# A change to a kernel

A Trainium2 kernel in raw Bass. Each change is traced through the code before it is run; then its result is given, and at the end why.

## The inputs

From the reference program:

~~~python
D_MODEL = 1024
BATCH = 1
SEQ = 128
DEPTH = 1
DEC_BATCH = 1
DEC_SEQ = 512
PAST_LEN = 128
GRID_W = 64
EPS = 1e-6
HY_CH = 512
HY_SHORT = 3
HY_EMB = 33
HY_FILT_HID = 64
HY_MIN_DECAY = math.log(1e-2) / 1.5
HY_MAX_DECAY = math.log(1e-2) / 0.3
GLA_HEADS = 4
GLA_DK = 64
GLA_DV = 128
GLA_KEY = GLA_HEADS * GLA_DK
GLA_VAL = GLA_HEADS * GLA_DV
GLA_RANK = 16
GLA_GATE_NORM = 16.0
GLA_CHUNK = 64
MIX_W = HY_CH + GLA_VAL
IN_COLS = 3 * HY_CH + 2 * GLA_KEY + 2 * GLA_VAL + 2 * GLA_RANK
PEER_HEADS = 8
PEER_NKEYS = 128
PEER_EXPERTS = PEER_NKEYS * PEER_NKEYS
PEER_DQ = 256
PEER_TOPK = 16
PEER_BLOCK = 128
kernel_name = "hyena_gla_peer_diffusion_step"
~~~

The reference program's inputs, by name, type and shape:

~~~text
x_prompt: float32 [1, 128, 1024]
x_sample: float32 [1, 512, 1024]
state_gla: float32 [1, 1, 2, 4, 64, 128]
c: float32 [1, 1024]
c_ctx: float32 [1024]
w_ada: float32 [1, 1024, 6144]
b_ada: float32 [1, 6144]
norm_pre1: float32 [1, 1024]
norm_post1: float32 [1, 1024]
norm_pre2: float32 [1, 1024]
norm_post2: float32 [1, 1024]
w_in: float32 [1, 1024, 3104]
hy_conv_w: float32 [1, 3, 1536]
hy_conv_b: float32 [1, 1536]
hf_w1: float32 [1, 33, 64]
hf_b1: float32 [1, 64]
hf_w2: float32 [1, 64, 64]
hf_b2: float32 [1, 64]
hf_w3: float32 [1, 64, 1024]
hf_freq: float32 [1, 64]
hy_bias: float32 [1, 512]
gla_w2_f: float32 [1, 16, 256]
gla_b_f: float32 [1, 256]
gla_w2_b: float32 [1, 16, 256]
gla_b_b: float32 [1, 256]
gla_norm: float32 [1, 128]
w_out: float32 [1, 1024, 1024]
peer_wq: float32 [1, 1024, 2048]
peer_keys: float32 [1, 8, 2, 128, 128]
peer_u: float32 [1, 16384, 1024]
peer_v: float32 [1, 16384, 1024]
~~~

## The kernel

This version passes the check below. Parts that the changes do not touch are left out, as marked.

~~~python
import math
from contextlib import ExitStack
import numpy as np
import concourse.bass as bass
from concourse import mybir
ALU = mybir.AluOpType
ACT = mybir.ActivationFunctionType
AX_X = mybir.AxisListType.X
F32 = mybir.dt.float32
F32R = mybir.dt.float32r
U32 = mybir.dt.uint32
U16 = mybir.dt.uint16
BF16 = mybir.dt.bfloat16
P = 128
D = 1024
KD = D // P
LP, LS = 128, 512
T = LP + LS
TH = T // 2
NT = T // P
HY = 512
CT = HY // P
SHORT = 3
ROW = 64
EMB, HID = 33, 64
DK, DV, HEADS = 64, 128, 4
RANK = 16
LRB = 32
LRM = LRB + RANK
GATE_NORM = 16.0
EPS = 1e-6
W_V, W_OG, W_QK, W_LR = 2048, 2560, 1536, 3072
PH, NKEYS, TOPK = 8, 128, 16
HP = 2 * PH
HK = PH * TOPK
NBLK = 128
KiB = 1024
NEG = -3.0e38
C_BADA = 0
# ... lines 40 to 43 left out
C_CW = C_POST2 + KD
C_CB = C_CW + SHORT * 3 * CT
C_HB = C_CB + 3 * CT
C_GB = C_HB + CT
C_ALL = C_GB + 4
NADA = 12
ADA_1, ADA_2 = 4, 10
TD = T - P
NTD = TD // P
TU = NT - 1
TA = TD - P
BLK_A = 52
NB_B = 16
QB = P // 4 // NB_B
TB = 4 * QB
BLK_C = BLK_A + NTD * NB_B
RING = 8
R2 = 4
GSLOT = 4
THALF = P // 2
NHALF = TD // THALF
POOL_FROM = 24
NDOT = 2 * HK
U_LAST = 44
DOTS_B = 2
DOTS_C = 1
GELU_U = U_LAST + 1
TURN_U = U_LAST + 2
TURN_BANK = (BLK_A + TURN_U + 2) % 4
def dots_before(n):
    m = n - BLK_A
    if m <= U_LAST:
        return -(-HK * m // (U_LAST + 1))
    if n <= BLK_C:
        return HK + DOTS_B * (m - U_LAST - 1)
    d = dots_before(BLK_C)
    if n <= NBLK:
        return d + DOTS_C * (n - BLK_C)
    return min(NDOT, d + DOTS_C * (NBLK - BLK_C) + 5 * (n - NBLK) // 3)
def dots_at(n):
    return range(dots_before(n), dots_before(n + 1))
GELU_P = next(n for n in range(NBLK) if dots_before(NBLK + n) == NDOT) + 1
V_FROM = GELU_P + 2
def values_before(n):
    return max(0, -(-HK * (n - V_FROM) // (NBLK - V_FROM)))
def values_at(n):
    return range(values_before(n), values_before(n + 1))
T_EARLY = 4
CAND = [(0, 2, 16), (2, 2, 8), (4, 4, 4), (8, 8, 2)]
NCAND = sum(na * nb for _, na, nb in CAND)
MIX_ORDER = [("mix", 0), ("mix", 1), ("mix", 2), ("turn", 0), ("mix", 3), ("turn", 1), ("mix", 4), ("turn", 2),
             ("turn", 3), ("ada", 10), ("turn", 4), ("ada", 11)]
KD_1 = 2
CG = 32
KV_ORDER = [(0, "f"), (0, "b"), (1, "f"), (4, "b"), (2, "f"), (3, "b"), (3, "f"), (2, "b")]
def seq_of(tile):
    return 0 if tile == 0 else 1
def bass_hybrid_layer(nc, x, cvec, w_ada, w_in, w_out, w_q, cols, hfcols, hf_w1, hf_w2, hf_w3,
                      gla_w2, gnorm, state, keys_t, u_t, u_rows, v_tab, zfeat, decay, tab_fwd, tab_inv, tab_p,
                      masks, ident_d, iota_d, out, out_state):
    a_dram = nc.dram_tensor("gelu_scratch", [P, NBLK, TA], F32, kind="Internal").ap()
    g_dram = nc.dram_tensor("gate_scratch", [NHALF, P, NBLK, THALF], F32, kind="Internal").ap()
    x_dram = nc.dram_tensor("residual_scratch", [T, D], F32, kind="Internal").ap()
    ctx = ExitStack()
    with ctx:
        base = 16 * KiB + 256
        def at(name, kib, shape, dt=F32):
            return nc.alloc_sbuf_tensor_at(name, shape, dt, offset=int(base + kib * KiB))
        def sem(name):
            return ctx.enter_context(nc.semaphore(name))
# ... lines 114 to 147 left out
        o_sb = at("o_sb", 148, [P, NT, 512])
        osq = at("osq", 146, [P, HEADS, DV])
        lr_sb = at("lr_sb", 178, [LRM, T])
        mix_sb = at("mix_sb", 148, [P, NT, D])
        diag = at("diag", 168, [P, 2, 512])
        sq_scr = at("sq_scr", 172, [P, D])
        h2T = at("h2T", 128, [P, KD, T])
        scores = at("scores", 148, [P, NT, HP, NKEYS])
        keysT = at("keysT", 188, [P, HP, NKEYS])
        qbuf = at("qbuf", 28, [P, 2, T])
        qwhi = at("qwhi", 128, [P, 2, KD, 128], F32R)
        qwlo = at("qwlo", 136, [P, 2, KD, 128], F32R)
        srep = at("srep", 201, [P, NKEYS])
        crep = at("crep", 128, [P, NCAND])
        cand = at("cand", 129, [P, PH, NCAND])
        oneh = at("oneh", 132, [P, HK, 16])
        cols_hk = at("cols_hk", 28, [P, 3, TD])
        uraw = at("uraw", 80, [P, 4, KD, 128])
        uhi = at("uhi", 96, [P, 2, KD, 128], F32R)
        ulo = at("ulo", 104, [P, 2, KD, 128], F32R)
        aout = at("aout", 112, [P, 4, TA])
        eA = at("eA", 122, [P, RING, 128])
        eB = at("eB", 126, [P, 2, TB, 128])
        gst = at("gst", 139, [P, 2, 128, 64])
        ugat = at("ugat", 0, [P, GSLOT, D])
        junk = at("junk", 134, [P, D])
        h2row = [at("h2row_u", 36, [P, D]), at("h2row_p", 16, [P, D])]
        h2turn = at("h2turn", 144, [P, D])
        idxs = at("idxs", 118, [P, 2, HK], U32)
        dots = at("dots", 119, [P, 2, HK])
        gate_s = at("gate_s", 120, [P, 2, HK])
        vraw = [at(f"vraw{b}", k, [P, D]) for b, k in enumerate((122, 126, 130, 28))]
        ain = [at(f"ain{b}", k, [P, R2, TA]) for b, k in enumerate((139, 96))]
# ... lines 181 to 184 left out
        vlo = at("vlo", 187, [P, R2, D], F32R)
        vgat = at("vgat", 40, [P, GSLOT, D])
        y0 = at("y0", 56, [P, D])
        x1b = at("x1b", 60, [P, NT, D])
        yout = at("yout", 80, [P, NT, D])
        place = [203 * KiB]
        def small(name, shape, dt=F32):
            n = int(np.prod(shape[1:])) * 4
            t = nc.alloc_sbuf_tensor_at(name, shape, dt, offset=base + place[0])
            place[0] += (n + 31) // 32 * 32
            return t
        ident = small("ident", [P, 128])
        iota = small("iota", [P, 128])
# ... lines 198 to 211 left out
        hbend = at("hbend", 201, [P, 4, NT])
        mask = at("mask", 201.25, [P, 2, 128])
        hfc = at("hfc", 202.25, [HID, 3])
        fw1 = at("fw1", 197, [EMB, HID])
        fw2 = at("fw2", 197.5, [HID, HID])
        modrow = at("modrow", 36, [P, 2, 512])
        zf = at("zf", 60, [EMB, T])
        ft = at("ft", 64, [HID, 2, T])
        gw2 = at("gw2", 183, [LRM, 256])
        gnrow = at("gnrow", 202.5, [P, 128])
        st_out = at("st_out", 196, [P, 2, 2, 128])
        sval = at("sval", 196, [P, NT, HP, 16])
        sidx = at("sidx", 33, [P, NT, HP, 16], U16)
        selw = at("selw", 188, [P, NT, 3, HK])
        work = at("work", 140, [P, 10, HK])
        itopf = at("itopf", 145, [P, HP, 16])
        ps = ctx.enter_context(nc.psum_tensor("ps", [P, 8, 512], F32))
        order = ["fa_p", "fa_s", "ada0", "fb_p", "fb_s", "ada1", "adc0", "ada2"]
        order += [f"fc{t}{d}" for t in range(NT) for d in "fb"]
        order += ["adc1", "ada3", "adc2", "adc3"]
        order += [f"kd{f}{d}" for f in range(KD_1) for d in "cs"]
        order += ["tr1_p0", "tr1_p1"] + [f"tr1_{k}" for k in range(KD)]
        order += [f"kd{f}{d}" for f in range(KD_1, NT) for d in "cs"]
        order += [f"hy{c}{s}" for c in range(3 * CT) for s in "ps"]
        order += [f"v{t}" for t in range(NT)]
        order += [f"zt{t}" for t in range(NT)]
        order += [f"zd{f}{d}" for f in range(NT) for d in "cs"]
        order += ["lrp", "lrs"]
        order += [f"yi{c}{s}" for c in range(CT) for s in "ps"]
        order += [f"qk{c}{s}" for c in range(4) for s in "ps"]
        order += [f"la{j}{s}" for j in range(4) for s in "ps"]
        order += ["ada4", "ada5", "og0", "og1", "adc4", "adc5", "ada6", "ada7", "og2", "og3", "og4", "adc6", "adc7"]
        order += [f"kT{c}" for c in range(NT)]
# ... lines 245 to 253 left out
        order += ["adc10", "adc11"] + [f"h{x}{h}" for x in "up" for h in range(2)]
        for h in range(HP):
            order += [f"q{h}p", f"q{h}s"]
            if h == 0:
                order += [f"gr1{s}{h_}" for s in range(2) for h_ in range(2)]
            else:
                order += [f"sc{h-1}p", f"sc{h-1}s"]
        order += [f"sc{HP-1}p", f"sc{HP-1}s"]
        unit = {u: n for n, u in enumerate(order)}
        assert len(unit) == len(order)
        bank_full = sem("bank_full")
        drained = [sem(f"drained{b}") for b in range(8)]
        def bank(u, a=0, b=512):
            return ps[:, unit[u] % 8, a:b]
        def wait_bank_free(eng, u):
            if unit[u] >= 8:
                eng.wait_ge(drained[unit[u] % 8], unit[u] // 8)
        def wait_unit(eng, u):
            eng.wait_ge(bank_full, unit[u] + 1)
        def drain_of(u):
            return drained[unit[u] % 8]
        def wait_drained(eng, u):
            eng.wait_ge(drained[unit[u] % 8], unit[u] // 8 + 1)
# ... lines 277 to 343 left out
        def last_unit(l):
            kind, i = l
            if kind == "ada":
                return f"ada{i}"
            if kind == "out":
                return f"mx{i // 512}{NT - 1}"
            if kind == "q":
                return f"q{i // P + 3}s"
            return {0: "hy3s", 512: "hy7s", 1024: "hy11s", W_V: f"v{NT - 1}", W_OG: f"og{NT - 1}", W_QK: "qk3s"}[i]
        def wtile(l):
            return wring[:, wslot[l] % 3]
        def wait_w(eng, l):
            eng.wait_ge(w_landed[wslot[l] % 3], 16 * (wslot[l] // 3 + 1))
        scols = slice(LP, T)
        def seq_cols(s):
            return (0, LP) if s == "p" else (LP, T)
# ... lines 360 to 375 left out
        ulo_ready = sem("ulo_ready")
# ... lines 377 to 381 left out
        cl_full = sem("cl_full")
        cl_drained = sem("cl_drained")
# ... lines 384 to 406 left out
        def loop(eng, n, body, *more):
            body(0, True, *more)
            with eng.Fori(1, n) as it:
                body(it, False, *more)
        def y_bank(t):
            return (2 + 2 * t) % 8
        block = ctx.enter_context(nc.Block())
        @block.sync
        def _(sp_):
            def small_load(dst, src, s):
                sp_.dma_start(dst, src).then_inc(s, 16)
# ... lines 418 to 425 left out
            def load_w(l):
                kind, i = l
                n = wslot[l]
                if n >= 3:
                    wait_unit(sp_, last_unit(loads[n - 3]))
                src, c0 = {"ada": (w_ada, 512 * i), "in": (w_in, i), "out": (w_out, i), "q": (w_q, i)}[kind]
                sp_.dma_start(wtile(l), src.rearrange("(k p) n -> p k n", p=P)[:, :, c0:c0 + 512]
                              ).then_inc(w_landed[n % 3], 16)
# ... lines 434 to 469 left out
            def load_u(n, slot):
                sp_.dma_start(uraw[:, slot], u_t[bass.ds(n, 1)].rearrange("o p k e -> p (o k) e")
                              ).then_inc(u_landed[slot], 16)
            def store_a(n, slot):
                sp_.wait_ge(gelu_done, n + 1)
                sp_.dma_start(a_dram[:, bass.ds(n, 1), :].rearrange("p o t -> p (o t)"), aout[:, slot]
                              ).then_inc(a_stored[slot], 16)
# ... lines 477 to 479 left out
            def step_a(it, first):
                for b in range(4):
                    n = it * 4 + b
                    store_a(n, b)
                    sp_.wait_ge(uhi_ready, n + 1)
                    sp_.wait_ge(ulo_ready, n + 1)
                    load_u(n + 4, b)
            loop(sp_, BLK_A // 4, step_a)
            HALF = NB_B // 2
            def store_g(c, half, part_):
                ii = slice(64 * part_, 64 * part_ + 64)
                sp_.dma_start(g_dram[bass.ds(c, 1)].rearrange("o p i t -> (o p) i t")[:, ii], gst[:, half, ii]
                              ).then_inc(g_stored[half], 16)
            def step_b(it, first):
                for b in range(NB_B):
                    n = it * NB_B + b + BLK_A
                    store_a(n, b % 4)
                    sp_.wait_ge(uhi_ready, n + 1)
                    sp_.wait_ge(ulo_ready, n + 1)
                    load_u(n + 4, b % 4)
                    if b == 0 and not first:
# ... lines 501 to 509 left out
            def load_2(n):
                b = n % R2
                if n >= R2:
                    sp_.wait_ge(vhi_ready, n - R2 + 1)
                    sp_.wait_ge(vlo_ready, n - R2 + 1)
                sp_.dma_start(vraw[b][:], v_tab[n * P:(n + 1) * P, :]).then_inc(v_landed[b], 16)
            def load_gates(m):
                if m >= 2:
                    sp_.wait_ge(w_ready, R2 * (m - 1))
                sp_.dma_start(ain[m % 2][:].rearrange("p i t -> p (i t)"),
                              a_dram[:, R2 * m:R2 * (m + 1), :].rearrange("p i t -> p (i t)")).then_inc(a_landed[m % 2], 16)
                if m >= 2:
                    sp_.wait_ge(wlo_ready, R2 * (m - 1))
                sp_.dma_start(gin[m % 2][:].rearrange("p c i t -> p c (i t)"),
                              g_dram[:, :, R2 * m:R2 * (m + 1), :].rearrange("c p i t -> p c (i t)")).then_inc(g_landed[m % 2], 16)
            for n in range(BLK_C, NBLK):
                store_a(n, n % 4)
                if n + 4 < NBLK:
                    sp_.wait_ge(uhi_ready, n + 1)
                    sp_.wait_ge(ulo_ready, n + 1)
                    load_u(n + 4, n % 4)
                if n == BLK_C + 2:
# ... lines 532 to 534 left out
                if n == BLK_C + 6:
                    for b in range(2):
                        sp_.wait_ge(g_stored[b], 32 * NTD)
                    for b in range(4):
                        sp_.wait_ge(a_stored[b], 16 * (BLK_C // 4))
# ... lines 540 to 554 left out
        def _(pe):
            def rows(t):
                return slice(t * P, (t + 1) * P)
            def transposes(u, pieces):
                wait_bank_free(pe, u)
                for j, a in enumerate(pieces):
                    last = pe.transpose(bank(u, j * P, (j + 1) * P), a, ident[:])
                last.then_inc(bank_full, 1)
            def both(up, us, m, pieces, wait=None):
                wait_bank_free(pe, up)
                wait_bank_free(pe, us)
                n = len(pieces)
                for j, (w, ap, as_) in enumerate(pieces):
                    p_ = pe.matmul(bank(up, 0, LP)[0:m], w, ap, start=(j == 0), stop=(j == n - 1))
                    s_ = pe.matmul(bank(us)[0:m], w, as_, start=(j == 0), stop=(j == n - 1))
                    if j == n - 1:
                        p_.then_inc(bank_full, 1)
                s_.then_inc(bank_full, 1)
            def ada(i):
                u = f"ada{i}"
                wait_w(pe, ("ada", i))
                wait_bank_free(pe, u)
                for k in range(KD):
                    g = k % 4
                    last = pe.matmul(bank(u)[CG * g:CG * (g + 1)], cs[:, k, :], wtile(("ada", i))[:, k, :],
                                     start=(k < 4), stop=(k >= KD - 4))
                last.then_inc(bank_full, 1)
            def ada_cols(i):
                u = f"adc{i}"
                pe.wait_ge(modrow_ready, i + 1)
                wait_bank_free(pe, u)
                for c in range(4):
                    last = pe.matmul(bank(u, 2 * c, 2 * c + 2), modrow[:, i % 2, c * P:(c + 1) * P], pick[:], start=True, stop=True)
                last.then_inc(bank_full, 1)
# ... lines 589 to 610 left out
            def spectrum(name, a_c, a_s, f0=0, f1=NT):
                for f in range(f0, f1):
                    for j, (d, a) in enumerate((("c", a_c), ("s", a_s))):
                        u = f"{name}{f}{d}"
                        wait_bank_free(pe, u)
                        if f == 0:
                            last = pe.matmul(bank(u), tabp[:, j], a(0), start=True, stop=True)
                        else:
                            for t in range(4):
                                last = pe.matmul(bank(u), tab[:, t, j, (f - 1) * P:f * P], a(1 + t),
                                                 start=(t == 0), stop=(t == 3))
                        last.then_inc(bank_full, 1)
# ... lines 623 to 640 left out
            def by_token(name, l, tiles=range(NT)):
                wait_w(pe, l)
                for t in tiles:
                    u = f"{name}{t}"
                    wait_bank_free(pe, u)
                    for k in range(KD):
                        last = pe.matmul(bank(u), hT[:, k, rows(t)], wtile(l)[:, k, :], start=(k == 0), stop=(k == KD - 1))
                    last.then_inc(bank_full, 1)
# ... lines 649 to 659 left out
            for c in range(CT):
# ... lines 661 to 663 left out
                pe.matmul(bank(up, 0, LP), Yc[:, 0, cc], tabp[:, 2], start=True, stop=False)
                pe.matmul(bank(up, 0, LP), Yn[:, 0, cc], tabp[:, 3], start=False, stop=True).then_inc(bank_full, 1)
                wait_bank_free(pe, us)
                for f in range(4):
# ... lines 668 to 737 left out
            def gate_rows(g):
                for n in range(4):
                    u = f"gr{g}{n // 2}{n % 2}"
                    pe.wait_ge(diag_ready, 4 * g + n + 1)
                    wait_bank_free(pe, u)
                    pe.matmul(bank(u), ones_m[:], diag[:, n % 2], start=True, stop=True).then_inc(bank_full, 1)
# ... lines 744 to 773 left out
            def key_scores(h):
                wait_drained(pe, f"q{h}p")
                wait_drained(pe, f"q{h}s")
                wait_bank_free(pe, f"sc{h}p")
                pe.matmul(bank(f"sc{h}p", 0, NKEYS), qbuf[:, h % 2, 0:LP], keysT[:, h, :], start=True, stop=True
                          ).then_inc(bank_full, 1)
                wait_bank_free(pe, f"sc{h}s")
                for t in range(1, NT):
                    last = pe.matmul(bank(f"sc{h}s", (t - 1) * NKEYS, t * NKEYS), qbuf[:, h % 2, rows(t)],
                                     keysT[:, h, :], start=True, stop=True)
                last.then_inc(bank_full, 1)
            def three_parts(ua, ub, whi_, wlo_):
                wait_bank_free(pe, ua)
                wait_bank_free(pe, ub)
                for k in range(KD):
                    for j, (w, h) in enumerate(((whi_, h2hi), (whi_, h2lo), (wlo_, h2hi))):
                        st, en = k == 0 and j == 0, k == KD - 1 and j == 2
                        first = pe.matmul(bank(ua, 0, TH), w[:, k, :], h[:, k, 0:TH], start=st, stop=en)
                        last = pe.matmul(bank(ub, 0, TH), w[:, k, :], h[:, k, TH:T], start=st, stop=en)
                first.then_inc(bank_full, 1)
                last.then_inc(bank_full, 1)
# ... lines 795 to 806 left out
            def first_products(n, b, first, beside=None):
                pe.wait_ge(uhi_ready, n + 1)
                pe.wait_ge(ulo_ready, n + 1)
                if not (first and b < 4):
                    pe.wait_ge(gelu_done, n - 3)
# ... lines 812 to 820 left out
            def step_a(it, first):
                for b in range(4):
                    first_products(it * 4 + b, b, first)
            def slots_to_rows(d):
                if d >= NTD:
                    return
                pe.wait_ge(sel_ready, d + 1)
                if d >= 2:
                    pe.wait_ge(cl_drained, d - 1)
                for j in range(3):
                    last = pe.transpose(ps[:, 6 + d % 2, j * P:(j + 1) * P], selw[:, 1 + d, j, :], ident[:])
                last.then_inc(cl_full, 1)
            loop(pe, BLK_A // 4 - 1, step_a)
            for n in range(BLK_A - 4, BLK_A):
                first_products(n, n % 4, False, slots_to_rows if n == BLK_A - 1 else None)
            def step_b(it, first, turn_after=None, take_before=None):
                for b in range(NB_B):
                    def gate_matrix(k):
                        q = 4 * QB * b + k
                        tok = it * P + q
                        quad = q // 4
                        if q % 4 == 0 and not (first and quad < 4):
                            pe.wait_ge(gate_staged, it * 32 + quad - 3)
                        pe.wait_ge(onehot_ready, tok + 1)
                        if k == 0:
                            pe.wait_ge(onehot_j_ready, it * NB_B + b + 1)
                        o_ = ps[:, 4 + quad % 4, (q % 4) * P:(q % 4 + 1) * P]
                        pe.matmul(o_, eB[:, b % 2, k], eA[:, q % RING], start=True, stop=True).then_inc(onehot_used, 1)
# ... lines 849 to 851 left out
                    if b == turn_after:
                        pe.wait_ge(w0_ready, 1)
                        pe.wait_ge(gelu_done, BLK_A + TURN_U - 1)
                        pe.transpose(ps[:, TURN_BANK, 0:P], dots[:, 0, :], ident[:]).then_inc(w_turned, 1)
            loop(pe, NTD - 2, step_b)
            step_b(NTD - 2, False, TURN_U % NB_B)
# ... lines 858 to 860 left out
            def second_ready(n):
                pe.wait_ge(vhi_ready, n + 1)
                pe.wait_ge(whi_ready, n + 1)
                pe.wait_ge(vlo_ready, n + 1)
                pe.wait_ge(wlo_ready, n + 1)
            def second_products(b, t, start, stop):
                for h in range(2):
                    for j, (w, v) in enumerate(((whi, vhi), (whi, vlo), (wlo, vhi))):
                        last = pe.matmul(ps[:, y_bank(t) + h, :], w[:, b, (t - 1) * P:t * P], v[:, b, h * 512:(h + 1) * 512],
                                         start=(start and j == 0), stop=(stop and j == 2))
                return last
            def step_2(it, first):
                for b in range(R2):
                    second_ready(it * R2 + b)
                    for t in range(1, NT):
                        if first and b == 0 and t == 1:
                            pe.wait_ge(gate_staged, TD // 4)
                        if first and b == 0 and t == 3:
                            pe.wait_ge(gelu_done, NBLK)
                        last = second_products(b, t, first and b == 0, False)
                    last.then_inc(s2_used, 1)
# ... lines 882 to 888 left out
        PI = 3.1415925
        MAGIC = 12582912.0
        @block.vector
        def _(dve):
            chain = [0]
            def seq(ins):
                chain[0] += 1
                ins.then_inc(seq_dve, 1)
                dve.wait_ge(seq_dve, chain[0])
            def rsqrt_mean(row, n, width, ms, rt, parts=1):
                v = stat[:, row, 0:n]
                if parts == 2:
                    seq(dve.tensor_tensor(v, v, stat[:, row, n:2 * n], ALU.add))
                dve.tensor_scalar(v, v, 1.0 / width, EPS, ALU.mult, ALU.add).then_inc(ms, 1)
                dve.wait_ge(rt, 1)
                seq(dve.reciprocal(v, v))
# ... lines 905 to 910 left out
            for layer, (name, b) in enumerate((("fa", 0), ("fb", 1))):
# ... lines 912 to 921 left out
                seq(dve.tensor_tensor(ft[:, 0], ft[:, 0], ft[:, 1], ALU.add))
                dve.tensor_scalar(ft[:, 0], ft[:, 0], PI, -PI, ALU.min, ALU.max).then_inc(f_arg, 1)
                dve.wait_ge(f_sin, layer + 1)
            def modulation(i):
                u = f"adc{i}"
                wait_unit(dve, u)
                seq_pair = bank(u, 0, 8).rearrange("p (c s) -> p c s", s=2)
                dve.tensor_tensor(mod[:, 4 * i:4 * i + 4, :], seq_pair,
                                  colv[:, C_BADA + 4 * i:C_BADA + 4 * i + 4].unsqueeze(2).broadcast_to([P, 4, 2]),
                                  ALU.add).then_inc(drain_of(u), 1)
                wait_drained(dve, u)
# ... lines 933 to 952 left out
            def modulated(dst, c, g):
                seq(dve.scalar_tensor_tensor(dst[:], mod[:, c:c + KD, :], 1.0,
                                             colv[:, g:g + KD].unsqueeze(2).broadcast_to([P, KD, 2]), ALU.add, ALU.mult))
# ... lines 956 to 1061 left out
            def er_of(r, j, c):
                return er[r, 2 * j:2 * j + 2, c].unsqueeze(2).broadcast_to([r.stop - r.start, 2, P])
            dve.wait_ge(spd_zero, 1)
            def before_chunk(j, c):
                for h in range(2):
                    r = slice(64 * h, 64 * h + 64)
                    last = dve.tensor_tensor(spd[r, j, c - 1, :, h], s_cur[r, j], er_of(r, j, c), ALU.mult)
                return last
# ... lines 1070 to 1121 left out
            def wait_gate_rows(g):
                for n in range(4):
                    wait_drained(dve, f"gr{g}{n // 2}{n % 2}")
# ... lines 1125 to 1137 left out
            def rsqrt_of(v, ms, rt, n):
                dve.tensor_scalar(v, v, 1.0 / D, EPS, ALU.mult, ALU.add).then_inc(ms, 1)
                dve.wait_ge(rt, n)
                seq(dve.reciprocal(v, v))
            def mixed(t):
                dve.wait_ge(mix_ssq, t + 1)
                v = stat[:, 2, t:t + 1]
                seq(dve.tensor_tensor(v, stat[:, 2, 8 + 2 * t:9 + 2 * t], stat[:, 2, 9 + 2 * t:10 + 2 * t], ALU.add))
                rsqrt_of(v, mix_ms, mix_rt, t + 1)
                seq(dve.scalar_tensor_tensor(mix_sb[:, t], mix_sb[:, t], v, g1row[:, seq_of(t)], ALU.mult, ALU.mult))
                dve.tensor_tensor(x_sb[:, t], x_sb[:, t], mix_sb[:, t], ALU.add).then_inc(x1_ready, 1)
                dve.wait_ge(x1_ssq, t + 1)
                v = stat[:, 3, t:t + 1]
                rsqrt_of(v, x1_ms, x1_rt, t + 1)
                dve.tensor_scalar(mix_sb[:, t], x_sb[:, t], v, None, ALU.mult).then_inc(xn2_ready, 1)
            def turned(t):
                s = seq_of(t)
                for h in range(2):
                    u = f"tr2_{t}{h}"
                    wait_unit(dve, u)
                    for j in range(4):
                        k = 4 * h + j
                        last = dve.tensor_scalar(h2T[:, k, t * P:(t + 1) * P], bank(u, j * P, (j + 1) * P), scale2[:, k, s:s + 1],
                                                 mod[:, 3 * KD + k, s:s + 1], ALU.mult, ALU.add)
                    last.then_inc(drain_of(u), 1)
# ... lines 1163 to 1168 left out
            def best_keys(t, h):
                s_ = scores[:, t, h]
                v_, i_ = sval[:, t, h], sidx[:, t, h]
                seq(dve.max(v_[:, 0:8], s_))
                seq(dve.match_replace(srep[:], v_[:, 0:8], s_, NEG))
                dve.max_index(i_[:, 0:8], v_[:, 0:8], s_)
                seq(dve.max(v_[:, 8:16], srep[:]))
                seq(dve.max_index(i_[:, 8:16], v_[:, 8:16], srep[:]))
            best = work[:, 0]
            pos = work[:, 1].bitcast(U32)
            def best_experts(t):
                val4 = sval[:, t].rearrange("p (h w) k -> p h w k", w=2)
                seq(dve.tensor_copy(itopf[:], sidx[:, t]))
                off = 0
                for a0, na, nb in CAND:
# ... lines 1184 to 1188 left out
                for h in range(PH):
                    c_ = cand[:, h]
                    b0, b1 = best[:, 16 * h:16 * h + 8], best[:, 16 * h + 8:16 * h + 16]
                    seq(dve.max(b0, c_))
                    seq(dve.match_replace(crep[:], b0, c_, NEG))
                    dve.max_index(pos[:, 16 * h:16 * h + 8], b0, c_)
                    seq(dve.max(b1, crep[:]))
                    seq(dve.max_index(pos[:, 16 * h + 8:16 * h + 16], b1, crep[:]))
                bv = best.rearrange("p (h k) -> p h k", k=TOPK)
                seq(dve.tensor_tensor(selw[:, t, 2].rearrange("p (h k) -> p h k", k=TOPK), bv,
                                      bv[:, :, 0:1].broadcast_to([P, PH, TOPK]), ALU.subtract))
                sh = [work[:, 2 + j].bitcast(U32) for j in range(4)]
# ... lines 1201 to 1203 left out
                seq(last)
                seq(dve.scalar_tensor_tensor(ra, sh[1], -2.0, sh[0], ALU.add, ALU.max))
                seq(dve.scalar_tensor_tensor(ra, sh[2], -8.0, ra, ALU.add, ALU.max))
                seq(dve.scalar_tensor_tensor(ra, sh[3], -24.0, ra, ALU.add, ALU.max))
                seq(dve.tensor_scalar(rb, ra, 8.0, 16.0, ALU.mult, ALU.add))
                seq(dve.scalar_tensor_tensor(rb, ra, 16.0, rb, ALU.mult, ALU.min))
                for m, c in ((4.0, 32.0), (2.0, 48.0)):
                    seq(dve.tensor_scalar(tmp, ra, m, c, ALU.mult, ALU.add))
                    seq(dve.tensor_tensor(rb, rb, tmp, ALU.min))
                seq(dve.tensor_tensor(rb, pos, rb, ALU.subtract))
                i4 = itopf[:].rearrange("p (h w) k -> p h w k", w=2)
                for j, rank in enumerate((ra, rb)):
                    seq(dve.tensor_tensor(oneh[:], rank.unsqueeze(2).broadcast_to([P, HK, 16]),
                                          iota[:, 0:16].unsqueeze(1).broadcast_to([P, HK, 16]), ALU.is_equal))
                    o4 = oneh[:].rearrange("p (h k) a -> p h k a", k=TOPK)
                    seq(dve.tensor_tensor(o4, o4, i4[:, :, j, :].unsqueeze(2).broadcast_to([P, PH, TOPK, 16]), ALU.mult))
                    seq(dve.tensor_reduce(selw[:, t, j], oneh[:], AX_X, ALU.add))
            dve.wait_ge(h2lo_ready, NT)
            dve.wait_ge(stored, 16)
            for h in range(HP):
                up, us = f"sc{h}p", f"sc{h}s"
                wait_unit(dve, up)
                dve.tensor_copy(scores[:, 0, h], bank(up, 0, NKEYS)).then_inc(drain_of(up), 1)
                wait_unit(dve, us)
                dve.tensor_copy(scores[:, 1:NT, h], bank(us).rearrange("p (t n) -> p t n", n=NKEYS)).then_inc(drain_of(us), 1)
                wait_drained(dve, up)
                wait_drained(dve, us)
                for t in range(T_EARLY):
                    best_keys(t, h)
            wait_gate_rows(1)
            for t in range(T_EARLY, NT):
                for h in range(HP):
                    best_keys(t, h)
            dve.wait_ge(h2row_ready, 1)
            for x, t in enumerate((TU, 0)):
                best_experts(t)
                seq(dve.scalar_tensor_tensor(work[:, 9], selw[:, t, 0], float(NKEYS), selw[:, t, 1], ALU.mult, ALU.add))
                dve.tensor_copy(idxs[:, x], work[:, 9]).then_inc(idx_ready, 1)
            for t in range(1, TU):
                best_experts(t)
            dve.sem_inc(topk_exp_in, 1)
            dve.wait_ge(topk_exp, 1)
            for t in range(NT):
                ev = selw[:, t, 2].rearrange("p (h k) -> p h k", k=TOPK)
                seq(dve.tensor_reduce(work[:, 2, 0:PH], ev, AX_X, ALU.add))
                seq(dve.reciprocal(work[:, 2, 0:PH], work[:, 2, 0:PH]))
                norm = work[:, 2, 0:PH].unsqueeze(2).broadcast_to([P, PH, TOPK])
                if t == 0:
                    seq(dve.tensor_tensor(gate_s[:, 1].rearrange("p (h k) -> p h k", k=TOPK), ev, norm, ALU.mult))
                elif t == TU:
                    dve.tensor_tensor(gate_s[:, 0].rearrange("p (h k) -> p h k", k=TOPK), ev, norm, ALU.mult).then_inc(sel_ready, 1)
                    dve.wait_ge(sel_ready, t)
                else:
                    dve.tensor_tensor(ev, ev, norm, ALU.mult).then_inc(sel_ready, 1)
                    dve.wait_ge(sel_ready, t)
            for d in range(NTD):
                dd = slice(d * P, (d + 1) * P)
                dve.wait_ge(cl_full, d + 1)
                c3 = cols_hk[:, 0:3, dd]
                dve.tensor_copy(c3, ps[:, 6 + d % 2, 0:3 * P].rearrange("p (j n) -> p j n", j=3)).then_inc(cl_drained, 1)
                dve.wait_ge(cl_drained, d + 1)
            dve.wait_ge(x1_stored, 16)
            dve.wait_ge(ulo_ready, BLK_A + 1)
            def split_u(n, b):
                dve.wait_ge(uhi_ready, n + 1)
                dve.wait_ge(h_full, n - 1)
                dve.tensor_tensor(ulo[:, b % 2], uraw[:, b % 4], uhi[:, b % 2].bitcast(F32), ALU.subtract).then_inc(ulo_ready, 1)
            def dot(g):
                x, k = g // HK, g % HK
                if g:
                    dve.wait_ge(dot_done, g)
                dve.wait_ge(u_gathered[g % GSLOT], 16 * (g // GSLOT + 1))
                dve.tensor_tensor_reduce(junk[:], ugat[:, g % GSLOT], h2row[x][:], 1.0, 0.0, ALU.mult, ALU.add,
                                         dots[:, x, k:k + 1]).then_inc(dot_done, 1)
            def slot_weights(x):
                dve.wait_ge(dots_gelu, x + 1)
                dve.tensor_tensor(dots[:, x], dots[:, x], gate_s[:, x], ALU.mult).then_inc(w0_ready, 1)
            for n in range(BLK_A, BLK_C):
                m = n - BLK_A
                if m == TURN_U + 1:
                    dve.wait_ge(w_turned, 1)
                    dve.tensor_copy(cols_hk[:, 2, TA:TD], ps[:, TURN_BANK, 0:P]).then_inc(w_taken, 1)
                    dve.wait_ge(w_taken, 1)
                for k in range(TB):
                    q = TB * m + k
                    if q >= RING:
                        dve.wait_ge(onehot_used, q + 1 - RING)
                    dve.tensor_scalar(eA[:, q % RING], iota[:], cols_hk[:, 0, q:q + 1], cols_hk[:, 2, q:q + 1],
                                      ALU.is_equal, ALU.mult).then_inc(onehot_ready, 1)
                    if k == 3:
                        split_u(n + 1, n + 1)
                    if k % 3 == 1:
                        for g in dots_at(n)[k // 3:k // 3 + 1]:
                            dot(g)
                if m == TURN_U:
                    slot_weights(0)
            for n in range(BLK_C, NBLK):
                if n + 1 < NBLK:
                    split_u(n + 1, n + 1)
                for g in dots_at(n):
                    dot(g)
            def weight(n):
                s, m = n % R2, n // R2
                if s == 0:
                    dve.wait_ge(a_landed[m % 2], 16 * (m // 2 + 1))
                    dve.wait_ge(g_landed[m % 2], 16 * (m // 2 + 1))
                g_ = gin[m % 2][:, 0:TA // THALF, s]
                dve.tensor_tensor(g_, g_, ain[m % 2][:, s].rearrange("p (c t) -> p c t", t=THALF), ALU.mult).then_inc(w_ready, 1)
            def low_parts(n):
                s = n % R2
                dve.wait_ge(vhi_ready, n + 1)
                dve.tensor_tensor(vlo[:, s], vraw[s][:], vhi[:, s].bitcast(F32), ALU.subtract).then_inc(vlo_ready, 1)
                dve.wait_ge(whi_ready, n + 1)
                dve.tensor_tensor(wlo[:, s].rearrange("p (c t) -> p c t", t=THALF), gin[n // R2 % 2][:, :, s],
                                  whi[:, s].bitcast(F32).rearrange("p (c t) -> p c t", t=THALF), ALU.subtract).then_inc(wlo_ready, 1)
            def add_value(g):
                s = g % GSLOT
                dve.wait_ge(v_gathered[s], 16 * (g // GSLOT + 1))
                if g == 0:
                    dve.wait_ge(w0_ready, 2)
                    dve.tensor_scalar(y0[:], vgat[:, s], dots[:, 1, 0:1], None, ALU.mult).then_inc(v_added, 1)
                else:
                    dve.wait_ge(v_added, g)
                    dve.scalar_tensor_tensor(y0[:], vgat[:, s], dots[:, 1, g:g + 1], y0[:], ALU.mult, ALU.add
                                             ).then_inc(v_added, 1)
# ... lines 1329 to 1339 left out
            def finish(n, t):
                dve.wait_ge(y_ssq, n + 1)
                v = stat[:, 0, t:t + 1]
                rsqrt_of(v, y_ms, y_rt, n + 1)
                y_ = y0[:] if t == 0 else ps[:, y_bank(t):y_bank(t) + 2, :].rearrange("p a e -> p (a e)")
                seq(dve.scalar_tensor_tensor(yout[:, t], y_, v, g2row[:, seq_of(t)], ALU.mult, ALU.mult))
                dve.tensor_tensor(yout[:, t], yout[:, t], x1b[:, t], ALU.add).then_inc(y_fin, 1)
# ... lines 1347 to 1350 left out
        def _(act):
            chain = [0]
            def seq(ins):
                chain[0] += 1
                ins.then_inc(seq_act, 1)
                act.wait_ge(seq_act, chain[0])
            def move(u, dst, src=None, func=ACT.Copy, **kw):
                wait_unit(act, u)
                act.activation(dst, bank(u) if src is None else src, func, **kw).then_inc(drain_of(u), 1)
            def mod_row(i):
                if i >= 2:
                    wait_unit(act, f"adc{i - 2}")
                move(f"ada{i}", modrow[:, i % 2])
                wait_drained(act, f"ada{i}")
                act.sem_inc(modrow_ready, 1)
# ... lines 1366 to 1438 left out
            def gate_rows(g):
                for n in range(4):
                    s, h = n // 2, n % 2
                    move(f"gr{g}{s}{h}", (g1row, g2row)[g][:, s, h * 512:(h + 1) * 512])
# ... lines 1443 to 1459 left out
            def turned(t):
                for h in range(2):
                    wait_drained(act, f"tr2_{t}{h}")
                act.activation(h2hi[:, :, t * P:(t + 1) * P], h2T[:, :, t * P:(t + 1) * P], ACT.Copy).then_inc(h2hi_ready, 1)
# ... lines 1464 to 1474 left out
            def split_q(h):
                l = ("q", 512 * (h // 4))
                if h % 4 == 0:
                    wait_w(act, l)
                if h >= 2:
                    wait_unit(act, f"q{h - 2}s")
                act.activation(qwhi[:, h % 2], wtile(l)[:, :, (h % 4) * P:(h % 4 + 1) * P], ACT.Copy).then_inc(qwhi_ready, 1)
# ... lines 1482 to 1495 left out
            act.activation(h2row[1][:], h2turn[:], ACT.Copy).then_inc(h2row_ready, 1)
            def split_u(n, b, first):
                act.wait_ge(u_landed[b % 4], n_round(n, b))
                if not (first and b < 2):
                    act.wait_ge(h_full, n - 1)
                    act.wait_ge(ulo_ready, n - 1)
                act.activation(uhi[:, b % 2], uraw[:, b % 4], ACT.Copy).then_inc(uhi_ready, 1)
            def n_round(n, b):
                return (n - b % 4) * 4 + 16
            def gelu(n, b, first):
                act.wait_ge(h_full, n + 1)
                if not first:
                    act.wait_ge(a_stored[b % 4], (n - b % 4) * 4)
                act.activation(aout[:, b % 4], ps[:, b % 4, 0:TA], ACT.Gelu_apprx_tanh).then_inc(gelu_done, 1)
            split_u(0, 0, True)
            def pair(n, b, first, first_split):
                split_u(n + 1, b + 1, first_split)
                gelu(n, b, first)
            def stage(it, b, first):
                for quad in range(QB * b, QB * b + QB):
                    act.wait_ge(onehot_used, it * P + 4 * (quad + 1))
                    half, off = quad // 16, (quad % 16) * 4
                    if quad % 16 == 0 and not first:
                        act.wait_ge(g_stored[half], it * 32)
                    act.activation(gst[:, half, :, off:off + 4], ps[:, 4 + quad % 4, :].rearrange("p (q i) -> p i q", q=4),
                                   ACT.Copy).then_inc(gate_staged, 1)
            def slot_keys(m):
                act.wait_ge(cl_drained, m // NB_B + 1)
                if m >= 2:
                    act.wait_ge(onehot_used, TB * (m - 1))
                for k in range(TB):
                    q = TB * m + k
                    last = act.activation(eB[:, m % 2, k], iota[:], ACT.Abs, bias=cols_hk[:, 1, q:q + 1], scale=-1.0)
                seq(last)
                act.activation(eB[:, m % 2], eB[:, m % 2], ACT.Relu, bias=1.0, scale=-1.0).then_inc(onehot_j_ready, 1)
            def slot_gelu(x):
                act.wait_ge(dot_done, HK * (x + 1))
                act.activation(dots[:, x], dots[:, x], ACT.Gelu_apprx_tanh).then_inc(dots_gelu, 1)
            for b in range(4):
                pair(b, b, True, b == 0)
            with act.Fori(1, BLK_A // 4 - 1) as it:
                for b in range(4):
                    pair(it * 4 + b, b, False, False)
            for n in range(BLK_A - 4, BLK_A):
                if n == BLK_A - 2:
                    act.wait_ge(topk_exp_in, 1)
                    act.activation(selw[:, :, 2], selw[:, :, 2], ACT.Exp).then_inc(topk_exp, 1)
                if n == BLK_A - 1:
                    slot_keys(0)
                pair(n, n % 4, False, False)
            def step_b(it, first):
                for b in range(NB_B):
                    n = it * NB_B + b + BLK_A
                    split_u(n + 1, b + 1, False)
                    if n == BLK_A + GELU_U:
                        slot_gelu(0)
                    if n + 1 < BLK_C:
                        slot_keys(n + 1 - BLK_A)
                    stage(it, b, first)
                    gelu(n, b, False)
            for it in range(NTD):
                step_b(it, it == 0)
            def high_v(n):
                s = n % R2
                if n >= R2:
                    act.wait_ge(s2_used, n - R2 + 1)
                act.wait_ge(v_landed[s], 16 * (n // R2 + 1))
                act.activation(vhi[:, s], vraw[s][:], ACT.Copy).then_inc(vhi_ready, 1)
            def high_w(n):
                act.wait_ge(w_ready, n + 1)
                act.activation(whi[:, n % R2].rearrange("p (c t) -> p c t", t=THALF), gin[n // R2 % 2][:, :, n % R2], ACT.Copy
                               ).then_inc(whi_ready, 1)
            for n in range(BLK_C, NBLK):
                if n + 1 < NBLK:
                    split_u(n + 1, (n + 1) % 4, False)
                if n == NBLK - 1:
                    for b in range(R2):
                        high_v(b)
                gelu(n, n % 4, False)
            for n in range(NBLK):
                if n >= R2:
# ... lines 1577 to 1580 left out
            for t in range(NT):
                if t == 0:
                    act.wait_ge(v_added, HK)
                else:
                    act.wait_ge(y_tile, t)
# ... lines 1586 to 1590 left out
        def _(pool):
            pool.memset(w_lr[:], 0.0).then_inc(w_lr_clear, 1)
            wait_unit(pool, f"yi{CT - 1}s")
            pool.memset(spd[:], 0.0).then_inc(spd_zero, 1)
            pool.wait_ge(ld_lr, 16 * 5)
            for t in range(NT):
                wait_drained(pool, f"og{t}")
                o_ = og_sb[:, t].rearrange("p (h e) -> p h e", e=DV)
                pool.tensor_tensor(o_, o_, gnrow[:].unsqueeze(1).broadcast_to([P, HEADS, DV]), ALU.mult).then_inc(gate_ready, 1)
            for t in range(NT):
                tt = slice(t * P, (t + 1) * P)
                pool.wait_ge(h2hi_ready, t + 1)
                pool.tensor_tensor(h2lo[:, :, tt], h2T[:, :, tt], h2hi[:, :, tt].bitcast(F32), ALU.subtract).then_inc(h2lo_ready, 1)
            for h in range(HP):
                l = ("q", 512 * (h // 4))
                pool.wait_ge(qwhi_ready, h + 1)
                if h % 4 == 0:
                    wait_w(pool, l)
                pool.tensor_tensor(qwlo[:, h % 2], wtile(l)[:, :, (h % 4) * P:(h % 4 + 1) * P], qwhi[:, h % 2].bitcast(F32),
                                   ALU.subtract).then_inc(qwlo_ready, 1)
            def split_u(n, b, first):
                pool.wait_ge(uhi_ready, n + 1)
                if not (first and b < 2):
                    pool.wait_ge(h_full, n - 1)
                pool.tensor_tensor(ulo[:, b % 2], uraw[:, b % 4], uhi[:, b % 2].bitcast(F32), ALU.subtract).then_inc(ulo_ready, 1)
            def step_u(it, first):
                for b in range(4):
                    split_u(it * 4 + b, b, first)
            def gather_u(g):
                if g >= GSLOT:
                    pool.wait_ge(dot_done, g - GSLOT + 1)
                pool.indirect_dma_start(out=ugat[:, g % GSLOT], out_offset=None, in_=u_rows,
                                        in_offset=bass.IndirectOffsetOnAxis(ap=idxs[:, g // HK, g % HK:g % HK + 1], axis=0)
                                        ).then_inc(u_gathered[g % GSLOT], 16)
            def gather_v(k):
                if k >= GSLOT:
                    pool.wait_ge(v_added, k - GSLOT + 1)
                pool.indirect_dma_start(out=vgat[:, k % GSLOT], out_offset=None, in_=v_tab,
                                        in_offset=bass.IndirectOffsetOnAxis(ap=idxs[:, 1, k:k + 1], axis=0)
                                        ).then_inc(v_gathered[k % GSLOT], 16)
            step_u(0, True)
            with pool.Fori(1, POOL_FROM // 4) as it:
                step_u(it, False)
            pool.wait_ge(x1_stored, 16)
            pool.wait_ge(idx_ready, 1)
            for b in range(GSLOT):
                split_u(POOL_FROM + b, b, False)
                gather_u(b)
            with pool.Fori(POOL_FROM // 4 + 1, BLK_A // 4) as it:
                step_u(it, False)
            split_u(BLK_A, 0, False)
            pool.wait_ge(idx_ready, 2)
            for g in range(GSLOT, NDOT):
                gather_u(g)
            pool.wait_ge(h_full, NBLK)
            for k in range(GSLOT):
                gather_v(k)
            for k in range(GSLOT, HK):
                gather_v(k)
def shape_constants():
    f32 = np.float32
    dec, feat = [], []
    deltas = np.abs(np.linspace(math.log(1e-2) / 1.5, math.log(1e-2) / 0.3, HY, dtype=f32))
    for L in (LP, LS):
        t = np.linspace(0.0, 1.0, L, dtype=f32)[:, None]
        dec.append(np.exp(-t * deltas[None, :]).astype(f32))
# ... lines 1657 to 1662 left out
    def tables(L):
        ang = np.pi * np.outer(np.arange(L), 2 * np.arange(L) + 1) / (2 * L)
        return np.cos(ang), np.sin(ang)
    C, S = tables(LS)
    fwd = np.stack([C, S], 1).reshape(4, P, 2, LS).transpose(1, 0, 2, 3)
    inv = np.stack([C.T / LS, S.T / LS], 1).reshape(4, P, 2, LS).transpose(1, 0, 2, 3)
    C, S = tables(LP)
# ... lines 1670 to 1672 left out
    c = {"zfeat": np.concatenate(feat, 1), "decay": decay, "tab_fwd": fwd, "tab_inv": inv, "tab_p": tabp,
         "masks": masks, "ident": np.eye(P), "iota": np.broadcast_to(np.arange(P), (P, P))}
    return {k: np.ascontiguousarray(v, dtype=f32) for k, v in c.items()}
def kernel(**inputs):
    import concourse.bacc as _bacc
    from concourse.bass_utils import run_bass_kernel_spmd as _run
    a = {k: np.asarray(v) for k, v in inputs.items()}
    def columns(v):
        return v.reshape(-1, P).T
    cols = [columns(a["b_ada"][0]), columns(a["norm_pre1"][0]), columns(a["norm_pre2"][0]),
            columns(a["norm_post1"][0]), columns(a["norm_post2"][0]),
# ... lines 1684 to 1702 left out
    for name, v in data.items():
        arrays[f"in_{name}"] = np.ascontiguousarray(v)
        args.append(nc.dram_tensor(f"in_{name}", v.shape, F32, kind="ExternalInput").ap())
    outs = [("out_x", [T, D]), ("out_state", [1, 1, 2, HEADS, DK, DV])]
    for name, shape in outs:
        args.append(nc.dram_tensor(name, shape, F32, kind="ExternalOutput").ap())
# ... lines 1709 to 1712 left out
def build(nc, args):
    args[-1] = args[-1].rearrange("b l q h d e -> (b l) q h d e")
    bass_hybrid_layer(nc, *args)
~~~

## The check

Each version is built for the chip and then run in the instruction-level simulator with its race detector on. The run must end, and the outputs must be finite and agree with the reference within bounds. A version can fail by a data race, a semaphore race, a deadlock, NaN or inf, wrong values, a read of memory that it has not written, or a refusal by the build. The simulator fills memory that was never written with NaN and refuses most reads of bytes that still belong to an earlier tile.

## Change 1, to the kernel above

~~~diff
--- before.py
+++ after.py
@@ -65,6 +65,8 @@
 POOL_FROM = 24
 NDOT = 2 * HK
 U_LAST = 44
+N_EARLY = 4
+DOTS_E = 2
 DOTS_B = 2
 DOTS_C = 1
 GELU_U = U_LAST + 1
@@ -72,8 +74,10 @@
 TURN_BANK = (BLK_A + TURN_U + 2) % 4
 def dots_before(n):
     m = n - BLK_A
+    if m <= 0:
+        return DOTS_E * max(0, m + N_EARLY)
     if m <= U_LAST:
-        return -(-HK * m // (U_LAST + 1))
+        return DOTS_E * N_EARLY - (-(HK - DOTS_E * N_EARLY) * m // (U_LAST + 1))
     if n <= BLK_C:
         return HK + DOTS_B * (m - U_LAST - 1)
     d = dots_before(BLK_C)
@@ -160,7 +164,7 @@
         srep = at("srep", 201, [P, NKEYS])
         crep = at("crep", 128, [P, NCAND])
         cand = at("cand", 129, [P, PH, NCAND])
-        oneh = at("oneh", 132, [P, HK, 16])
+        oneh = at("oneh", 132, [P, HK, 16], BF16)
         cols_hk = at("cols_hk", 28, [P, 3, TD])
         uraw = at("uraw", 80, [P, 4, KD, 128])
         uhi = at("uhi", 96, [P, 2, KD, 128], F32R)
@@ -224,7 +228,7 @@
         sidx = at("sidx", 33, [P, NT, HP, 16], U16)
         selw = at("selw", 188, [P, NT, 3, HK])
         work = at("work", 140, [P, 10, HK])
-        itopf = at("itopf", 145, [P, HP, 16])
+        itopf = at("itopf", 145, [P, HP, 16], BF16)
         ps = ctx.enter_context(nc.psum_tensor("ps", [P, 8, 512], F32))
         order = ["fa_p", "fa_s", "ada0", "fb_p", "fb_s", "ada1", "adc0", "ada2"]
         order += [f"fc{t}{d}" for t in range(NT) for d in "fb"]
@@ -1217,7 +1221,9 @@
                                           iota[:, 0:16].unsqueeze(1).broadcast_to([P, HK, 16]), ALU.is_equal))
                     o4 = oneh[:].rearrange("p (h k) a -> p h k a", k=TOPK)
                     seq(dve.tensor_tensor(o4, o4, i4[:, :, j, :].unsqueeze(2).broadcast_to([P, PH, TOPK, 16]), ALU.mult))
-                    seq(dve.tensor_reduce(selw[:, t, j], oneh[:], AX_X, ALU.add))
+                    for w in (8, 4, 2):
+                        seq(dve.tensor_tensor(oneh[:, :, 0:w], oneh[:, :, 0:w], oneh[:, :, w:2 * w], ALU.add))
+                    seq(dve.tensor_tensor(selw[:, t, j], oneh[:, :, 0], oneh[:, :, 1], ALU.add))
             dve.wait_ge(h2lo_ready, NT)
             dve.wait_ge(stored, 16)
             for h in range(HP):
@@ -1256,14 +1262,15 @@
                 else:
                     dve.tensor_tensor(ev, ev, norm, ALU.mult).then_inc(sel_ready, 1)
                     dve.wait_ge(sel_ready, t)
-            for d in range(NTD):
-                dd = slice(d * P, (d + 1) * P)
-                dve.wait_ge(cl_full, d + 1)
-                c3 = cols_hk[:, 0:3, dd]
-                dve.tensor_copy(c3, ps[:, 6 + d % 2, 0:3 * P].rearrange("p (j n) -> p j n", j=3)).then_inc(cl_drained, 1)
-                dve.wait_ge(cl_drained, d + 1)
+            def rows_to_columns():
+                for d in range(NTD):
+                    dd = slice(d * P, (d + 1) * P)
+                    dve.wait_ge(cl_full, d + 1)
+                    c3 = cols_hk[:, 0:3, dd]
+                    dve.tensor_copy(c3, ps[:, 6 + d % 2, 0:3 * P].rearrange("p (j n) -> p j n", j=3)).then_inc(cl_drained, 1)
+                    dve.wait_ge(cl_drained, d + 1)
             dve.wait_ge(x1_stored, 16)
-            dve.wait_ge(ulo_ready, BLK_A + 1)
+            dve.wait_ge(ulo_ready, BLK_A - N_EARLY + 1)
             def split_u(n, b):
                 dve.wait_ge(uhi_ready, n + 1)
                 dve.wait_ge(h_full, n - 1)
@@ -1278,6 +1285,12 @@
             def slot_weights(x):
                 dve.wait_ge(dots_gelu, x + 1)
                 dve.tensor_tensor(dots[:, x], dots[:, x], gate_s[:, x], ALU.mult).then_inc(w0_ready, 1)
+            for n in range(BLK_A - N_EARLY, BLK_A):
+                if n == BLK_A - 1:
+                    rows_to_columns()
+                split_u(n + 1, n + 1)
+                for g in dots_at(n):
+                    dot(g)
             for n in range(BLK_A, BLK_C):
                 m = n - BLK_A
                 if m == TURN_U + 1:
@@ -1533,11 +1546,11 @@
                 act.activation(dots[:, x], dots[:, x], ACT.Gelu_apprx_tanh).then_inc(dots_gelu, 1)
             for b in range(4):
                 pair(b, b, True, b == 0)
-            with act.Fori(1, BLK_A // 4 - 1) as it:
+            with act.Fori(1, BLK_A // 4 - 2) as it:
                 for b in range(4):
                     pair(it * 4 + b, b, False, False)
-            for n in range(BLK_A - 4, BLK_A):
-                if n == BLK_A - 2:
+            for n in range(BLK_A - 8, BLK_A):
+                if n == BLK_A - N_EARLY - 1:
                     act.wait_ge(topk_exp_in, 1)
                     act.activation(selw[:, :, 2], selw[:, :, 2], ACT.Exp).then_inc(topk_exp, 1)
                 if n == BLK_A - 1:
@@ -1636,9 +1649,8 @@
             for b in range(GSLOT):
                 split_u(POOL_FROM + b, b, False)
                 gather_u(b)
-            with pool.Fori(POOL_FROM // 4 + 1, BLK_A // 4) as it:
-                step_u(it, False)
-            split_u(BLK_A, 0, False)
+            for n in range(POOL_FROM + GSLOT, BLK_A - N_EARLY + 1):
+                split_u(n, n, False)
             pool.wait_ge(idx_ready, 2)
             for g in range(GSLOT, NDOT):
                 gather_u(g)
~~~

### Trace

1. Hunks in order.
 - Constants `N_EARLY = 4`, `DOTS_E = 2`.
 - `dots_before` gains a branch for `m <= 0` and a new slope up to `U_LAST`; this indexes `ugat`, `dots`.
 - `oneh` becomes BF16 at 132 KiB.
 - `itopf` becomes BF16 at 145 KiB.
 - The `tensor_reduce` into `selw[:, t, j]` becomes four adds.
 - The `cl_full`/`cl_drained` copy loop becomes `rows_to_columns()`, and the DVE's `ulo_ready` threshold goes from 53 to 49.
 - A new DVE loop covers blocks 48..51, with `split_u`, `dot` and the moved copies.
 - ACT: the dynamic loop is one trip shorter, and the Exp moves from block 50 to block 47.
 - Pool: its splits end at block 48, written statically.

2. Dot schedule. HK = 128, BLK_A = 52, QB = 2, TB = 8, BLK_C = 116. `dots_before(48)` = 0, then 2, 4, 6 for 49, 50, 51, and 8 at 52. For m = 1..44 the value is `8 - ((-120*m) // 45)` = 8 + ceil(120m/45): 11 at m = 1, 14 at m = 2, 126 at m = 44. At m = 45 the next branch gives 128. So `dots_at` is contiguous. Is any dot dropped by `dots_at(n)[k // 3:k // 3 + 1]`? The slots are k = 1, 4, 7, that is three per block, and the step is at most ceil(2.67) = 3. None is lost. Later blocks take two each; `dots_before(116)` is still 166, so GELU_P and V_FROM do not move.

3. BF16 values. `seq(dve.tensor_copy(itopf[:], sidx[:, t]))` writes key indices 0..127, and `oneh` holds 0 or 1. Integers up to 256 fit bf16's eight significant bits. After the product each row of 16 holds at most one nonzero, so the folds 16→8→4→2→1 add one value and zeros, exactly. The last add writes F32 `selw`. In `oneh[:, :, 0:w] + oneh[:, :, w:2 * w]` the output is the same pattern as the first input and disjoint from the second, so in-place overlap is harmless. Each fold is inside `seq`, so the read after write on the DVE, which the Trainium skill's VectorE page says program order does not make safe, is covered by a semaphore. Both inputs start on partition 0; SBUF only; all 16 columns were written by `is_equal`. No reduction instruction accumulates in bf16; these are plain tensor_tensor adds. The smaller tiles fit inside the old ones. The unprinted lines of `best_experts` (candidate sums, shifts) are not guessed at.

4. Ownership of `ulo`. Pool: 0..23 by `step_u`, 24..27 with the gathers, then `range(28, 49)` gives 28..48. DVE: n = 48..51 splits 49..52, and the BLK_A loop continues at 53. Every block is split once. Can increments of `ulo_ready` by two engines cross? The DVE waits for 49 before its first split; only Pool can supply those 49, and Pool makes no more. First DVE split, block 49: `uhi_ready` 50 and `h_full` 48, so PE has finished block 47, the last reader of `ulo[:, 1]`. Block 52: `h_full` 51 frees slot 0 from block 50. `uraw[:, b % 4]` is refilled only after SP sees `ulo_ready` n + 1. The shared semaphore stays ordered.

5. ACT. `Fori(1, 11)` covers blocks 4..43; the static loop covers 44..51. At n = 44 `gelu` waits `a_stored[0]` for 176 = 16·11, matching eleven earlier stores. At n = 47, b + 1 = 4: slot 0 and `n_round` = 48·4 + 16 = 208 = 16·13, the thirteenth load. The counts agree.

6. Does moving the Exp close a cycle? ACT at block 47 waits `topk_exp_in`. The DVE reaches that increment after `best_experts`, which in the printed lines waits on key scores, gate rows and `h2row_ready`, all served before the block loop. Pool at 24 waits `idx_ready`, incremented before that too. After the Exp, `pair(47)` issues `split_u(48)`; Pool splits 48; the DVE passes 49. Had the Exp stayed at block 50, PE would need `ulo` of 49 from a DVE still waiting for it; the move removes that cycle.

7. Blocks 48..51 by hand.
 - DVE n = 48: split 49 needs `uhi_ready` 50, from ACT `pair(48)`, whose split precedes its GELU. Dots 0 and 1 use gathers Pool made at blocks 24..27.
 - n = 49: split 50; dots 2, 3.
 - n = 50: split 51 needs `uhi_ready` 52 from `pair(50)` and `h_full` 50. Dots 4, 5 need Pool gathers, issued after split 48 and `idx_ready` 2; gather 4 waits `dot_done` 1, gather 5 waits 2. Both are already met.
 - n = 51: `rows_to_columns` waits `cl_full` 1.

8. Does `rows_to_columns` meet PE? PE's `first_products(51, ..., slots_to_rows)` needs `ulo_ready` 52, which is split 51 at n = 50, and `gelu_done` 48. Neither needs the column copies. `slots_to_rows` waits `sel_ready` 1..4, all raised earlier, and from d = 2 `cl_drained` d − 1, which the DVE raises as it copies. The calling lines inside `first_products` are left out, but the early return for `d >= NTD` fits repeated calls. ACT at 51 sits in `slot_keys(0)` on `cl_drained` 1; after that it splits 52. The DVE's own split 52 follows the copies and waits `uhi_ready` 53. PE does not need that to finish block 51. The chain resolves.

9. Removed waits. The DVE formerly passed `cl_full` 4 and `ulo_ready` 53 before its first dot. Do early dots rely on these for memory?
 - `junk` is 134–138 KiB: earlier `oneh` use is by the DVE and ends in `seq`; `qwlo` reads ended before the scores the DVE consumed; `eB` ends exactly at 134.
 - `dots` is 119–120: `aout` is 4·384·4 bytes, ending at 118, and `idxs` ends at 119.
 - `ugat` is 0–16, filled after Pool's `x1_stored`.
 - `h2row[0]` at 36–40: its writer is in left-out lines, but the DVE has waited `h2row_ready` and `topk_exp`.
 - `cols_hk` at 28–34 overlaps `sidx` at 33, whose last reader, the final `itopf` copy, precedes on the DVE with a wait.

10. `eB` written by ACT at block 51 (126–134) overlaps `crep`, `cand` and the start of `oneh`. ACT has passed `topk_exp_in`, raised after the last `best_experts`. PSUM banks 6 and 7 are written by PE only in block 51 and read after `cl_full`; products use banks n % 4. No new collision appears.

11. Weighing. No fault was found. The riskiest new access is the DVE's first write of `ulo[:, 1]` for block 49, closed by `dve.wait_ge(ulo_ready, BLK_A - N_EARLY + 1)` with `dve.wait_ge(h_full, n - 1)`; the riskiest wait is the moved `cl_full`, closed by split 51 preceding it. What remains is the left-out body of `first_products` and any builder objection to bf16 adds. The forecast is a pass.

Verdict before the run: it passes the check (chance of passing: 86 in 100).

### Result

The version passed the check. It also gave the right result on a Trainium2 chip.

## Why change 1 passed

A near version deadlocked:

~~~text
DeadlockException: Deadlock detected!
simulate(): machine quiescent with 26 timeline(s) still parked — deadlock:
  core 0 I-13617: parked on SemWait { wait: SyncWait { sync_type: semaphore, id: 208, ant_name: Some("cl_drained"), wait_mode: sem_ge_imm, wait_value: Some(1), wait_reg: None }, receive_overhead_ns: 8 }
  core 0 I-16058: parked on SemWait { wait: SyncWait { sync_type: semaphore, id: 183, ant_name: Some("dot_done"), wait_mode: sem_ge_imm, wait_value: Some(7), wait_reg: None }, receive_overhead_ns: 8 }
[cut]
~~~

From that version to this one:

~~~diff
--- before.py
+++ after.py
@@ -1287,7 +1287,7 @@
                 dve.tensor_tensor(dots[:, x], dots[:, x], gate_s[:, x], ALU.mult).then_inc(w0_ready, 1)
             for n in range(BLK_A - N_EARLY, BLK_A):
-                split_u(n + 1, n + 1)
                 if n == BLK_A - 1:
                     rows_to_columns()
+                split_u(n + 1, n + 1)
                 for g in dots_at(n):
                     dot(g)
~~~

The rule comes from the code: in block 51 the DVE must make the column copies before it splits block 52.

`slot_keys(0)` on ACT waits `cl_drained` 1, raised only by `rows_to_columns()`. ACT's split of block 52 comes after it, in `pair(51)`. The DVE's `split_u(52)` waits `uhi_ready` 53, which is that ACT split. At `n == BLK_A - 1` the passing version calls `rows_to_columns()` first, then `split_u(n + 1, n + 1)`. The copies need only PE's transposes, beside block 51. That block needs `ulo_ready` 52, raised by split 51 at n = 50.

The near version put the split first. The DVE then waits for `uhi_ready` 53, ACT waits for `cl_drained` 1, and neither moves. I-13617 is parked on exactly `cl_drained` 1. I-16058, parked on `dot_done` 7, is likely Pool's `gather_u(10)`: blocks 48 to 50 finish dots 0 to 5, so the count stays at 6, and dots 6 and 7 follow the stuck split. The message does not name the engines, and the DVE's wait is not in the printed part. In the first kernel Pool split block 52, and the DVE copied the columns before its `ulo_ready` 53 wait, so this cycle did not exist.

The trace in hindsight. Step 8 decided it: "ACT at 51 sits in `slot_keys(0)` on `cl_drained` 1", with split 52 after the copies. Step 11 names only split 51 as the closing line; the order of copies and split 52 matters equally.

Step 10 is false twice. "(126–134)" should be 126–130 KiB: `slot_keys(0)` writes `eB[:, 0]`, 8·128·4 bytes, which misses `oneh` at 132. "written by PE only in block 51" overlooks `gate_matrix`, whose banks `4 + quad % 4` include 6 and 7; its `onehot_ready` wait puts it after the copies.

Step 8's call of `slots_to_rows` and step 9's writer of `h2row[0]` rest on left-out lines. The pass settles these, and the bf16 doubt, for this build and run. Step 6's cycle with the Exp left at block 50 is not run.

To carry over. When work moves between engines inside a pipelined loop, follow each wait to the instruction that raises it and to what that engine waits for first; here one DVE statement order decided between a pass and a deadlock.
